# A change to a kernel

A Trainium2 kernel in raw Bass. Each change is traced through the code before it is run; then its result is given, and at the end why.

## The inputs

From the reference program:

~~~python
D_MODEL = 1024
BATCH = 1
SEQ = 128
DEPTH = 2
DEC_BATCH = 1
DEC_SEQ = 512
PAST_LEN = 128
GRID_W = 64
N_ATT_LAYERS = (DEPTH + 1) // 2
N_SSD_LAYERS = DEPTH // 2
EPS = 1e-6
MIX_W = D_MODEL
DA_HEADS = 4
DA_HD = 64
DA_QK_W = DA_HEADS * 2 * DA_HD
DA_V_W = DA_HEADS * 2 * DA_HD
POOL_W = MIX_W - DA_V_W
POOL_WINDOWS = (2, 4, 8, 16)
POOL_GROUPS = 4
POOL_GC = POOL_W // POOL_GROUPS
ATT_IN_W = 2 * DA_QK_W + DA_V_W + POOL_W
Q_BLOCK = 128
ROPE_THETA = 10000.0
ROPE_NF = DA_HD // 4
SSD_DI = 2 * D_MODEL
SSD_HEADDIM = 64
SSD_HEADS = SSD_DI // SSD_HEADDIM
SSD_GROUPS = 4
SSD_STATE = 128
SSD_CONV = 3
SSD_CHUNK = 128
SSD_XBC_W = SSD_DI + 2 * SSD_GROUPS * SSD_STATE
SSD_IN_W = SSD_DI + SSD_XBC_W + 2 * SSD_HEADS
D_FF = 2816
FFN_CONV = 3
kernel_name = "hybrid_diffusion_diffattn_pool_ssd_step"
~~~

The reference program's inputs, by name, type and shape:

~~~text
x_prompt: float32 [1, 128, 1024]
x_sample: float32 [1, 512, 1024]
cache_k: float32 [1, 1, 128, 4, 2, 64]
cache_v: float32 [1, 1, 128, 4, 128]
state_ssm_fwd: float32 [1, 1, 32, 64, 128]
state_ssm_bwd: float32 [1, 1, 32, 64, 128]
c: float32 [1, 1024]
c_ctx: float32 [1024]
ada_w: float32 [2, 1024, 6144]
ada_b: float32 [2, 6144]
norm_mix_g: float32 [2, 1024]
norm_ffn_g: float32 [2, 1024]
att_w_in: float32 [1, 1024, 2048]
att_lambda: float32 [1, 4, 64]
att_subln_g: float32 [1, 128]
pool_w: float32 [1, 4, 128, 128]
pool_scale: float32 [1, 512]
att_w_out: float32 [1, 1024, 1024]
ssd_w_in: float32 [1, 1024, 5184]
ssd_conv_w: float32 [1, 3, 3072]
ssd_conv_b: float32 [1, 3072]
ssd_dt_bias: float32 [1, 2, 32]
ssd_a_log: float32 [1, 2, 32]
ssd_d: float32 [1, 32]
ssd_norm_g: float32 [1, 2048]
ssd_w_out: float32 [1, 2048, 1024]
ffn_w_up: float32 [2, 1024, 5632]
ffn_conv_w: float32 [2, 3, 5632]
ffn_conv_b: float32 [2, 5632]
ffn_w_down: float32 [2, 2816, 1024]
final_norm_g: float32 [1024]
~~~

## The kernel

This version passes the check below. Parts that the changes do not touch are left out, as marked.

~~~python
import math
from contextlib import ExitStack
import numpy as np
import concourse.bass as bass
from concourse import mybir
F32 = mybir.dt.float32
F32R = mybir.dt.float32r
ALU = mybir.AluOpType
ACT = mybir.ActivationFunctionType
AXX = mybir.AxisListType.X
P = 128
D = 1024
# ... lines 13 to 18 left out
CHUNKS = 1 + NS // P
# ... lines 20 to 26 left out
GROUPS = 4
GH = 8
# ... lines 29 to 44 left out
PARAM_AT = {}
# ... lines 46 to 52 left out
def att_schedule():
    after = {}
    def put(t, q, *ev):
        after.setdefault((t, q), []).append(ev)
    for h in range(HEADS):
# ... lines 58 to 61 left out
        put(3 * h + 2, 3, "rotk", h)
        put(3 * h + 2, 3, "trk", h)
        put(b, 0, "trv", h)
        if h:
            put(b, 1, "ssO", h - 1)
        put(b, 1, "S", h, 0)
        put(b, 3, "S", h, 1)
        put(b, 3, "T", h, 0)
        if h:
            put(b, 3, "rbO", h - 1)
        put(b + 1, 1, "S", h, 2)
        put(b + 1, 1, "T", h, 1)
        put(b + 1, 1, "PV", h, 0)
        put(b + 1, 3, "S", h, 3)
        put(b + 1, 3, "T", h, 2)
        put(b + 1, 3, "PV", h, 1)
        put(b + 2, 1, "S", h, 4)
        put(b + 2, 1, "T", h, 3)
        put(b + 2, 1, "PV", h, 2)
        put(b + 2, 2, "T", h, 4)
        put(b + 2, 2, "PV", h, 3)
    put(15, 0, "PV", 3, 4)
    put(15, 1, "ssO", 3)
    put(15, 3, "rbO", 3)
    for g in range(3):
        put(13 + g, 2, "pool", g)
    put(15, 3, "pool", 3)
    out = []
    for t in range(16):
        for q in range(4):
            out.append(("mm", t, q))
            out += after.get((t, q), [])
# ... lines 94 to 97 left out
def uses_of(schedule, readers, expand):
    index, ends, count = {}, [], {"act": 0, "dve": 0}
    for ev in schedule:
        if ev[0] in readers:
            for key in expand(ev):
                index[key] = len(ends)
# ... lines 104 to 106 left out
    return index, ends
ATT_USE, ATT_END = uses_of(ATT, ATT_READER, lambda ev: [ev + (0,), ev + (1,)] if ev[0] == "S" else [ev])
def ssd_schedule():
    after = {}
    def put(e, q, *ev):
        after.setdefault((e, q), []).append(ev)
    for g in range(GROUPS):
        b = 10 * g
        put(b + 1, 1, "trB", g)
        for j in range(4):
# ... lines 117 to 136 stand in the diff
            out.append(("mm", e, q))
            out += sorted(after.pop((e, q), []), key=lambda ev: ev[1])
    for k in sorted(after):
        out += after[k]
    return out
SSD = ssd_schedule()
SSD_READER = {"trB": "act", "trx": "act", "init": "act", "csb": "dve", "csf": "dve", "cb": "dve", "yd": "dve",
              "yo": "dve", "yT": "dve", "stT": "act"}
SSD_USE, SSD_END = uses_of(
# ... lines 146 to 152 stand in the diff
    def __call__(self, instruction):
        instruction.then_inc(self.sem, 1)
        self.n += 1
    def wait(self):
        self.eng.wait_ge(self.sem, self.off + self.n)
    def turn(self, i, per):
# ... lines 159 to 162 left out
def bc(ap, at, n):
    shape = list(ap.shape)
    return ap.unsqueeze(at).broadcast_to(shape[:at] + [n] + shape[at:])
def build(nc, A, O):
    with ExitStack() as ctx:
        base = -(-nc.sbuf_base // 32) * 32
        top = [base]
        def at(name, shape, dt, offset):
            t = nc.alloc_sbuf_tensor_at(name, shape, dt, offset=offset)
            return t, offset + -(-4 * int(np.prod(shape[1:])) // 32) * 32
        def fixed(name, shape, dt=F32):
            t, top[0] = at(name, shape, dt, top[0])
            return t
        def phase(start, end=229344):
            here = [start]
            def alloc(name, shape, dt=F32):
                t, here[0] = at(name, shape, dt, here[0])
# ... lines 180 to 195 left out
        small = fixed("small", [P, 64])
# ... lines 197 to 202 left out
        y_hi, _ = at("y_hi", [P, 2 * KD, W], F32R, h_at)
# ... lines 204 to 206 left out
        yg, _ = at("yg", [P, 2 * KD, W], F32, g_at)
# ... lines 208 to 262 left out
        x_tok = [a(f"x_tok{i}", [P, CHUNKS, 512]) for i in range(2)]
        cx = a("cx", [P, W])
        R = a("R", [P, 2, GH, P])
        xdt = a("xdt", [P, 2, 512])
        xw = [a(f"xw{i}", [P, 512]) for i in range(2)]
# ... lines 268 to 274 left out
        dt, acs, dec, wst = (a(n, [P, CHUNKS, 64]) for n in ("dt", "acs", "dec", "wst"))
        a = phase(early_at, early_end)
        cbm = a("cbm", [P, 2, P])
        y1 = [a(f"y1_{i}", [P, 512]) for i in range(2)]
        eacs = a("eacs", [P, CHUNKS, 64])
        dt_x, dt_e, dt_s, dt_z, dt_p, da = (R[:, :, :, :].rearrange("p a b c -> p (a b c)")[:, i * 320:(i + 1) * 320]
# ... lines 281 to 284 left out
        scr_acs = nc.dram_tensor("scr_acs", (CHUNKS, 64, P), F32, kind="Internal").ap()
# ... lines 286 to 291 left out
        def sem(name):
            return ctx.enter_context(nc.semaphore(name))
        raw_in = [sem(f"raw_in{i}") for i in range(4)]
        ada0_in = [sem(f"ada0_in{i}") for i in range(5)]
        ada1_in = sem("ada1_in")
        consts_in, par_dma, x_dma, bcast_in, wdt_in, ones_done = (sem(n) for n in
                                                       ("consts_in", "par_dma", "x_dma", "bcast_in", "wdt_in", "ones_done"))
# ... lines 299 to 306 stand in the diff
        par_ps, par_done, svec_done, memset_done, xt_ps, xt_done, wdt_hi_done, lam_e = (sem(n) for n in (
            "par_ps", "par_done", "svec_done", "memset_done", "xt_ps", "xt_done", "wdt_hi_done", "lam_e"))
        abc_done, lam_s = sem("abc_done"), sem("lam_s")
        ada_mm, mod_done = sem("ada_mm"), sem("mod_done")
        sq_ready, ss_done, ms_done, root_done, diag_done, rb_done, t_done, h_hi_done, h_ready = (sem(n) for n in (
            "sq_ready", "ss_done", "ms_done", "root_done", "diag_done", "rb_done", "t_done", "h_hi_done", "h_ready"))
        att_mm, att_free_act, att_free_dve = sem("att_mm"), sem("att_free_act"), sem("att_free_dve")
        qkv_raw, q_roped, k_roped, v_done, smax, pexp, att_a = (sem(n) for n in (
            "qkv_raw", "q_roped", "k_roped", "v_done", "smax", "pexp", "att_a"))
        aT_done, o_copied, o_sqd, o_ms, o_root, o_dg, o_n, o_hi, pool_in, pool_y, pool_hi, g_ready = (sem(n) for n in (
            "aT_done", "o_copied", "o_sqd", "o_ms", "o_root", "o_dg", "o_n", "o_hi", "pool_in", "pool_y", "pool_hi",
            "mix_ready"))
        ffn_id, ffn_silu, hm_done, ffn_hi, f_ready = (sem(n) for n in ("ffn_id", "ffn_silu", "hm_done", "ffn_hi",
                                                                       "ffn_ready"))
        dt_mm, dt_xb, dt_exp, da_done, acs_mm, acs_done, tot_w, acs_exp, wst_done, acsT_ps, acsT_done = (
            sem(n) for n in ("dt_mm", "dt_xb", "dt_exp", "da_done", "acs_mm", "acs_done", "tot_w", "acs_exp",
                             "wst_done", "acsT_ps", "acsT_done"))
        ssd_mm, ssd_free_act, ssd_free_dve = sem("ssd_mm"), sem("ssd_free_act"), sem("ssd_free_dve")
        conv_id, conv_silu, zs_done, tok_done, xw_done, st_done, seg_done, seg_exp, cbm_done, W_done, y_done = (
            sem(n) for n in ("conv_id", "conv_silu", "zs_done", "tok_done", "xw_done", "st_done", "seg_done",
                             "seg_exp", "cbm_done", "W_done", "y_done"))
        st_copied, yg_done = sem("st_copied"), sem("yg_done")
        yn_hi, y_ready, y_sqd, y_ss, yr_ms, yr_root, yr_dg, yr_rb, yr_done = (sem(n) for n in (
            "yn_hi", "y_ready", "y_sqd", "y_ss", "yr_ms", "yr_root", "yr_dg", "yr_rb", "yr_done"))
        fin_ps, fin_y, so_x, da_read, pmat_in = sem("fin_ps"), sem("fin_y"), sem("so_x"), sem("da_read"), sem("pmat_in")
        y_stored = [sem("y_stored0"), sem("y_stored1")]
# ... lines 333 to 354 left out
        def ssd_end(key):
            who, n = SSD_END[SSD_USE[key]]
            return (ssd_free_act if who == "act" else ssd_free_dve), n
        def att_col(t):
            return (t % 3) * 512 + (t // 3) * P if t < 12 else 1536 + (t - 12) * P
        def ssd_tile(e):
            g, i = divmod(e, 10)
# ... lines 362 to 376 left out
        def _(sp):
# ... lines 378 to 426 left out
            sp.dma_start(lam_in[:, :, :], A["att_lambda"][0].partition_broadcast(P)).then_inc(bcast_in, 16)
# ... lines 428 to 431 left out
            sp.dma_start(d_bc[:, :], A["ssd_d"][0].partition_broadcast(P)).then_inc(bcast_in, 16)
# ... lines 433 to 445 left out
            sp.dma_start(inv_n[:, :], A["inv_n"][0].partition_broadcast(P)).then_inc(inv_in, 16)
            for h in range(2):
                sp.dma_start(v_tok[h][:, CHUNKS, :], A["cache_v"][0, 0, :, h, :]).then_inc((cv_dma0, cv_dma1)[h], 16)
            for t in range(4, 16):
# ... lines 450 to 452 left out
                if t % 3 == 2 and t < 14:
                    h = t // 3 - 1
                    sp.wait_ge(*att_end(("trv", h)))
                    sp.dma_start(O["new_cache_v"][0, 0, :, h, :], v_tok[h % 2][:, 0, :]).then_inc(v_stored, 16)
                    sp.wait_ge(*att_end(("trk", h)))
                    sp.dma_start(O["new_cache_k"][0, 0, :, h, :, :].rearrange("t c d -> t (c d)"), k_out[:, :]
                                 ).then_inc(k_stored, 16)
# ... lines 460 to 464 left out
            for t in range(16, 20):
# ... lines 466 to 468 left out
                if t == 17:
                    sp.wait_ge(*att_end(("trv", 3)))
                    sp.dma_start(O["new_cache_v"][0, 0, :, 3, :], v_tok[1][:, 0, :]).then_inc(v_stored, 16)
                    sp.wait_ge(*att_end(("trk", 3)))
                    sp.dma_start(O["new_cache_k"][0, 0, :, 3, :, :].rearrange("t c d -> t (c d)"), k_out[:, :]
                                 ).then_inc(k_stored, 16)
                if t > 16:
                    sp.wait_ge(pool_y, t - 16)
                    sp.dma_start(inv_n[:, :], A["inv_n"][t - 16].partition_broadcast(P)).then_inc(inv_in, 16)
            sp.wait_ge(g_ready, 8)
            sp.wait_ge(k_stored, 64)
            sp.wait_ge(v_stored, 64)
# ... lines 481 to 486 left out
            def ffn(l, t0):
                for p, (m0, n) in enumerate(PARTS):
# ... lines 489 to 512 left out
                    else:
                        with sp.Fori(0, n // 2) as i:
                            two_pairs(i)
                    down = first + 2 * n
                    with sp.Fori(0, 2) as i:
                        for j in range(4):
                            load(j, down + 4 * i + j, w_dn[l][:, m0:m0 + n, bass.ds((4 * i + j) * P, P)], n)
# ... lines 520 to 535 stand in the diff
                for d_, name in enumerate(("state_ssm_fwd", "state_ssm_bwd")):
                    src = A[name][0, 0, g * GH:(g + 1) * GH].rearrange("(q r) p n -> (r p) q n", r=2)
                    sp.dma_start(st_in[:, d_, :, :], src).then_inc(st_in_dma, 16)
            def state_stores(g):
                for d_, name in enumerate(("new_state_fwd", "new_state_bwd")):
# ... lines 541 to 546 stand in the diff
                    sp.wait_ge(acsT_done, 2)
                    sp.dma_start(scr_acs.rearrange("c h i -> h c i"),
                                 acsT.rearrange("p (c i) -> p c i", c=CHUNKS)).then_inc(acs_stored, 16)
# ... lines 550 to 569 stand in the diff
            with sp.Fori(1, 4) as i:
                for j in range(4):
                    load(j, T_O + 4 * i + j, w_so[:, (j % 2) * 8:(j % 2) * 8 + 8, bass.ds((2 * i + j // 2) * P, P)])
            ffn(1, T_F1)
            sp.wait_ge(f_ready, 2 * FT)
            sp.dma_start(fg_bc[:, :], A["final_norm_g"].partition_broadcast(P)).then_inc(fg_in, 16)
            for c in range(CHUNKS):
# ... lines 577 to 581 left out
            sp.wait_ge(k_stored, 64)
            sp.wait_ge(v_stored, 64)
            sp.wait_ge(st_stored, 128)
        @block.gpsimd
        def _(pool):
            nc.gpsimd.memset(ones[:, :], 1.0).then_inc(ones_done, 1)
            def split(j, t, i, k):
# ... lines 589 to 598 left out
                nc.gpsimd.tensor_tensor(w_lo[j % 2][:, 0:k, :], raw[j][:, 0:k, :], w_hi[j % 2][:, 0:k, :].bitcast(F32),
                                        ALU.subtract).then_inc(w_split, 1)
# ... lines 601 to 609 left out
        def _(pe):
            mm, tr = nc.tensor.matmul, nc.tensor.transpose
            def steps(t, slot, aslot, x_hi, x_lo, ks, k_of=lambda k: k, first=True, last=True, n=KD, ready=None):
                out = acc(aslot)
                for k in ks:
                    if ready is not None:
                        ready(k)
                    for i, (w, x) in enumerate(((w_hi, x_hi), (w_hi, x_lo), (w_lo, x_hi))):
                        for cols in HALVES:
                            ins = mm(out[:, cols], w[slot][:, k, :], x[:, k_of(k), cols],
# ... lines 620 to 845 left out
            for ev in SSD:
                kind = ev[0]
                if kind == "mm":
# ... lines 849 to 857 left out
                    if (e, q) == (0, 1):
                        pe.wait_ge(da_done, 1)
                        for c in range(CHUNKS):
                            for d_, m_ in enumerate((m_le, m_ge)):
                                mm(bank(4, 32, 64 * c + 32 * d_), m_, da3[:, c, 32 * d_:32 * d_ + 32], start=True,
                                   stop=True)
                        mm(bank(5, 320), ones[:, :], da, start=True, stop=True).then_inc(acs_mm, 1)
                    if (e, q) == (1, 0):
                        pe.wait_ge(acs_done, 1)
                        for c in range(CHUNKS):
                            ins = tr(ps[0:64, 512 * 6 + c * P:512 * 6 + (c + 1) * P] if c < 4 else
                                     ps[0:64, 512 * 7:512 * 7 + P], acs[:, c, :], ident)
# ... lines 870 to 872 left out
                    continue
                g = ev[1]
                if kind == "trB":
                    pe.wait_ge(conv_silu, 6 * g + 1)
                    for i in range(2):
# ... lines 878 to 881 left out
                        ins.then_inc(ssd_mm, 1)
                elif kind == "trx":
                    j = ev[2]
                    pe.wait_ge(conv_silu, 6 * g + 3 + j)
                    for i in range(2):
# ... lines 887 to 890 left out
                        ins.then_inc(ssd_mm, 1)
                elif kind == "init":
                    d_ = ev[2]
                    pe.wait_ge(st_in_dma, 32 * (g + 1))
# ... lines 895 to 897 left out
                    ins.then_inc(ssd_mm, 1)
                elif kind in ("csb", "csf"):
                    pe.wait_ge(xw_done, CS_AT[ev] + 1)
                    pe.wait_ge(*ssd_end(("trB", g, 1)))
                    b = ssd_begin(ev)
                    mm(bank(b), b_tok[g % 2][:, ev[2], :], xw[CS_AT[ev] % 2][:, :], start=True, stop=True
                       ).then_inc(ssd_mm, 1)
                elif kind == "cb":
                    pe.wait_ge(conv_silu, 6 * g + 2)
                    b = ssd_begin(ev)
                    cols = slice(chunk_col(ev[2]), chunk_col(ev[2]) + P)
# ... lines 909 to 921 stand in the diff
                    pe.wait_ge(st_done, CS_AT[("csb", g, 0) if c < 2 else ("csf", g, c - 1)] + 1)
                    cols = slice(chunk_col(c), chunk_col(c) + P)
                    for d_ in range(2):
                        b = ssd_begin(ev + (d_,))
                        src = st_f[c % 2][:, :] if d_ == 0 else st_b[:, c - 1, :]
                        mm(bank(b), cT[g % 2][:, cols], src, start=True, stop=True).then_inc(ssd_mm, 1)
                elif kind == "yT":
# ... lines 929 to 932 left out
                    ins.then_inc(ssd_mm, 1)
                elif kind == "stT":
                    pe.wait_ge(st_done, CS_AT[("csf", g, 0)] + 1)
                    for d_ in range(2):
# ... lines 937 to 939 left out
                        ins.then_inc(ssd_mm, 1)
            def so_acc(i, half, peeled):
                a_ = 2 * i + half
                for part in range(2):
# ... lines 944 to 951 left out
                    for k in range(KD):
# ... lines 953 to 955 left out
                        for i_, (w, x) in enumerate(((w_hi, y_hi), (w_hi, y_lo), (w_lo, y_hi))):
                            for cols in HALVES:
                                ins = mm(out[:, cols], w[part][:, k, :], x[:, kk, cols], start=kk == 0 and i_ == 0,
# ... lines 959 to 963 left out
            def y_sum(k):
                pe.wait_ge(y_sqd, k + 1)
                for c in range(CHUNKS):
                    ins = mm(bank(6, 1, c), sq[k % 2][:, chunk_col(c):chunk_col(c) + P], ones[:, 0:1],
                             start=k == 0 and c == 0, stop=k == 15 and c == 4, skip_group_check=True)
# ... lines 969 to 997 left out
        def _(act):
            A_ = nc.scalar.activation
            step = Steps(act, act_step)
            SCALE = HD ** -0.5
# ... lines 1002 to 1016 left out
            def norm(n):
                act.wait_ge(ms_done, n + 1)
                A_(small[:, 8:13], small[:, 0:5], ACT.Sqrt).then_inc(root_done, 1)
# ... lines 1020 to 1029 left out
            A_(a_bc[:, :], a_bc[:, :], ACT.Exp).then_inc(abc_done, 1)
            act.wait_ge(lam_s, 1)
            A_(small[:, 18:20], small[:, 16:18], ACT.Exp).then_inc(lam_e, 1)
# ... lines 1033 to 1035 left out
            for ev in ATT:
# ... lines 1037 to 1052 left out
                if kind == "trk":
                    h = ev[1]
                    b = att_wait(ev)
                    if h:
                        act.wait_ge(k_stored, 16 * h)
                    A_(kT[:, NP_ + NS:], bank(b, P, P), ACT.Copy)
                    A_(k_out[:, :], bank(b, P), ACT.Copy).then_inc(att_free_act, 1)
                elif kind == "trv":
                    h = ev[1]
                    b = att_wait(ev)
                    if h >= 2:
                        act.wait_ge(v_stored, 16 * (h - 1))
                    A_(v_tok[h % 2][:, 0:CHUNKS, :], bank(b, CHUNKS * P, 3 * P), ACT.Copy).then_inc(att_free_act, 1)
                elif kind == "S":
                    _, h, j = ev
                    n = 5 * h + j
                    for c in range(2):
# ... lines 1070 to 1075 left out
                        A_(prob[j % 2][:, c, 0:P if j == 0 else KEYS], src, ACT.Exp, bias=small[:, i:i + 1],
                           scale=SCALE, accum_out=small[:, i + 4:i + 5]).then_inc(att_free_act, 1)
# ... lines 1078 to 1093 left out
                elif kind == "ssO":
                    act.wait_ge(*att_end(ev))
                    A_(small[:, 40:45], small[:, 32:37], ACT.Sqrt).then_inc(o_root, 1)
# ... lines 1097 to 1116 left out
            def ffn(l, t0, a0):
                wc, bcol = PARAM_AT["ffn_conv_w"] + l * 132, PARAM_AT["ffn_conv_b"] + l * 44
                n_ = 2 * l + 1
                for p, (m0, n) in enumerate(PARTS):
                    tp, ap = t0 + 2 * m0 + 8 * p, a0 + 2 * m0 + 8 * p
                    f0 = FT * l + m0
                    def pair(i):
                        for half, buf in enumerate((cg, cv)):
# ... lines 1125 to 1133 left out
                            A_(buf[:, :], acc(half), ACT.Identity, bias=taps_of("", m + bcol),
                               scale=taps_of("", m + (wc + 44))).then_inc(ffn_id, 1)
# ... lines 1136 to 1157 left out
            step.wait()
            A_(dt_e, dt_e, ACT.Exp, scale=-1.0).then_inc(dt_exp, 1)
            act.wait_ge(tot_w, 1)
            A_(eacs[:, :, :], acs[:, :, :], ACT.Exp)
            A_(dec[:, :, :], dec[:, :, :], ACT.Exp)
            A_(wst[:, :, :], wst[:, :, :], ACT.Exp).then_inc(acs_exp, 1)
# ... lines 1164 to 1166 left out
            def ssd_wait(key):
                act.wait_ge(ssd_mm, SSD_USE[key] + 1)
                return 4 + SSD_USE[key] % 4
            def conv_row(name, i):
                return par[:, PARAM_AT[name] + i:PARAM_AT[name] + i + 1]
            def conv_buf(e):
                g, i = divmod(e, 10)
                return bT[g % 2] if i == 0 else cT[g % 2] if i == 1 else cx
            for ev in SSD:
                kind = ev[0]
                if kind == "mm":
                    _, e, q = ev
                    if q == 0:
                        continue
                    what, m = ssd_tile(e)
                    g, i = divmod(e, 10)
                    act.wait_ge(mm_done, T_E + e + 1)
                    if what == "z":
                        A_(yg[:, m, :], acc(e % 2), ACT.Silu).then_inc(acc_free_act, 1)
                        continue
                    if i < 2 and g >= 2:
                        act.wait_ge(y_done, 5 * (g - 1))
                    if i == 2 and g:
                        act.wait_ge(*ssd_end(("trx", g - 1, 3, 1)))
                    if i > 2:
                        act.wait_ge(*ssd_end(("trx", g, i - 3, 1)))
                    buf = conv_buf(e)
                    A_(buf[:, :], acc(e % 2), ACT.Identity, bias=conv_row("ssd_conv_b", m),
                       scale=conv_row("ssd_conv_w", 24 + m)).then_inc(conv_id, 1)
                    act.wait_ge(acc_free_dve, dve_accs(A_E + e))
                    A_(buf[:, :], buf[:, :], ACT.Silu).then_inc(conv_silu, 1)
                    continue
                g = ev[1]
                if kind in ("trB", "trx"):
                    for i in range(2):
                        b = ssd_wait(ev + (i,))
                        cs = slice(1, CHUNKS) if i == 0 else slice(0, 1)
                        dst = b_tok[g % 2][:, cs, :] if kind == "trB" else \
                            x_tok[g % 2][:, cs, ev[2] * P:(ev[2] + 1) * P]
                        if g >= 2 and i == 0 and (kind == "trB" or ev[2] == 0):
                            act.wait_ge(y_done, 5 * (g - 1))
                            act.wait_ge(st_done, CS_AT[("csf", g - 2, 3)] + 1)
                        A_(dst, bank(b, P * (4 if i == 0 else 1)).rearrange("p (c n) -> p c n", n=P), ACT.Copy
                           ).then_inc(ssd_free_act, 1)
                elif kind == "init":
                    d_ = ev[2]
                    b = ssd_wait(ev)
                    if g:
                        act.wait_ge(ssd_mm, SSD_USE[("yo", g - 1, 4, 1)] + 1)
# ... lines 1216 to 1223 stand in the diff
                        if g or d_:
                            act.wait_ge(st_stored, 16 * (2 * g + d_))
                        A_(st_out[:, :, :], bank(b).rearrange("p (q n) -> p q n", q=4), ACT.Copy
                           ).then_inc(ssd_free_act, 1)
            act.wait_ge(mm_done, T_E + 40)
            for k in range(16):
                act.wait_ge(*ssd_end(("yT", k // 4, 4)))
                A_(y_hi[:, k, :], yg[:, k, :], ACT.Copy, scale=pcol("ssd_norm_g", k)).then_inc(yn_hi, 1)
# ... lines 1232 to 1237 left out
            A_(small[:, 8:13], small[:, 0:5], ACT.Sqrt).then_inc(yr_root, 1)
# ... lines 1239 to 1247 left out
            A_(small[:, 8:13], small[:, 0:5], ACT.Sqrt).then_inc(root_done, 1)
        @block.vector
        def _(dve):
            tt, ts, stt, cp = nc.vector.tensor_tensor, nc.vector.tensor_scalar, nc.vector.scalar_tensor_tensor, \
# ... lines 1252 to 1257 left out
            def h_zeros():
# ... lines 1259 to 1261 left out
                step.wait()
            h_zeros()
            nc.vector.memset(small[:, 63:64], 0.0).then_inc(memset_done, 1)
            dve.wait_ge(par_ps, 1)
            step(cp(par[:, 0:512], bank(4)))
            step.wait()
            cp(par[:, 512:N_PARAM], bank(5, N_PARAM - 512)).then_inc(par_done, 1)
            def mod_evac(s):
                dve.wait_ge(ada_mm, s + 1)
                if isinstance(s, int):
                    dst, bias = mod[:, 2 * s:2 * s + 2, :], par[:, PARAM_AT["ada_b"] + 2 * s:PARAM_AT["ada_b"] + 2 * s + 2]
                else:
                    dst, bias = mod[:, bass.ds(2 * s, 2), :], par[:, bass.ds(2 * s + PARAM_AT["ada_b"], 2)]
                tt(dst, bank(6, 4).rearrange("p (a b) -> p a b", b=2), bc(bias, 2, 2), ALU.add).then_inc(mod_done, 1)
            def gains(n, after):
                dve.wait_ge(mod_done, after)
# ... lines 1278 to 1282 left out
            def inv_root(n):
                dve.wait_ge(ss_done, 8 * n + 8)
                ts(small[:, 0:5], bank(7, 5), 1.0 / D, EPS, ALU.mult, ALU.add).then_inc(ms_done, 1)
                dve.wait_ge(root_done, n + 1)
                step(nc.vector.reciprocal(small[:, 48:53], small[:, 8:13]))
                step.wait()
            def norm(n):
                inv_root(n)
                tt(diag[:, :, :], bc(ident, 1, CHUNKS), bc(small[:, 48:53], 2, P), ALU.mult).then_inc(diag_done, 1)
# ... lines 1292 to 1316 left out
            step.wait()
            step(nc.vector.tensor_reduce(small[:, 16:17], lam_in[:, 0, :], AXX, ALU.add))
            nc.vector.tensor_reduce(small[:, 17:18], lam_in[:, 2, :], AXX, ALU.add).then_inc(lam_s, 1)
# ... lines 1320 to 1323 left out
            step.wait()
# ... lines 1325 to 1329 left out
            step.wait()
            step(ts(small[:, 21:22], small[:, 20:21], -LAM_INIT, None, ALU.add))
            step.wait()
# ... lines 1333 to 1340 left out
            step.wait()
# ... lines 1342 to 1345 left out
            for ev in ATT:
                kind = ev[0]
                if kind == "mm":
# ... lines 1349 to 1353 left out
                    if t >= 12:
# ... lines 1355 to 1357 left out
                        if g:
                            step.wait()
# ... lines 1360 to 1363 left out
                        for d_ in range(g + 1):
# ... lines 1365 to 1370 left out
                            step.wait()
# ... lines 1372 to 1377 left out
                        step.wait()
# ... lines 1379 to 1383 left out
                if kind in ("rotq", "rotk"):
# ... lines 1385 to 1390 left out
                    step.wait()
                    tt(rtmp, bank(b), rope[:, 1, :], ALU.mult).then_inc(att_free_dve, 1)
                    step(tt(sam, sam, rope[:, 0, :], ALU.mult))
                    if kind == "rotq":
                        step(cp(qz[0:64, 0, 0:P], src[0:64, 0:P]))
                        step(cp(qz[64:128, 1, 0:P], src[64:128, 0:P]))
                        step.wait()
                        step(tt(qz[0:64, 0, P:], sam[0:64, :], rtmp[0:64, :], ALU.add))
                        step(tt(qz[64:128, 1, P:], sam[64:128, :], rtmp[64:128, :], ALU.add))
                        step.wait()
                        nc.vector.memset(small[:, 62:63], 0.0).then_inc(q_roped, 1)
                    else:
                        dve.wait_ge(att_mm, ATT_USE[("trk", h)] + 1)
                        step(cp(kT[:, 0:P], src[:, 0:P]))
                        step.wait()
                        step(tt(kT[:, P:P + NS], sam, rtmp, ALU.add))
                        step.wait()
                        nc.vector.memset(small[:, 61:62], 0.0).then_inc(k_roped, 1)
                elif kind == "S":
                    _, h, j = ev
                    for c in range(2):
# ... lines 1412 to 1415 left out
                        step.wait()
                        ts(small[:, i:i + 1], small[:, 54 + c:55 + c], -HD ** -0.5, None, ALU.mult
                           ).then_inc(smax, 1)
                elif kind == "T":
# ... lines 1420 to 1424 left out
                    step.wait()
# ... lines 1426 to 1429 left out
                    step.wait()
# ... lines 1431 to 1434 left out
                elif kind == "ssO":
                    h = ev[1]
                    b = att_wait(ev)
                    ts(small[:, 32:37], bank(b, 5), 1.0 / P, EPS, ALU.mult, ALU.add).then_inc(att_free_dve, 1)
                    dve.wait_ge(o_root, h + 1)
                    step(nc.vector.reciprocal(small[:, 45:50], small[:, 40:45]))
                    step.wait()
# ... lines 1442 to 1445 left out
                elif kind == "rbO":
# ... lines 1447 to 1455 left out
                    tt(g_lo[:, h, :], o_nrm[:, :], f32(g_hi[:, h, :]), ALU.subtract).then_inc(g_ready, 1)
                elif kind == "pool":
# ... lines 1458 to 1464 left out
                    tt(g_lo[:, 4 + g, :], pmul[:, :], f32(g_hi[:, 4 + g, :]), ALU.subtract).then_inc(g_ready, 1)
# ... lines 1466 to 1487 left out
            def ffn(l, t0, a0):
                wc = PARAM_AT["ffn_conv_w"] + l * 132
                n_ = 2 * l + 1
                for p, (m0, n) in enumerate(PARTS):
# ... lines 1492 to 1497 left out
                    def pair(i):
                        for half, buf in enumerate((cg, cv)):
# ... lines 1500 to 1503 left out
                            step.wait()
# ... lines 1505 to 1516 left out
                        tt(col(g_lo, i), hm[:, :], f32(col(g_hi, i)), ALU.subtract).then_inc(f_ready, 1)
# ... lines 1518 to 1535 left out
            step.wait()
# ... lines 1537 to 1540 left out
            tt(c64(dt_x), c64(bank(7, 320)), bc(dtb_bc[:, :], 1, CHUNKS), ALU.add).then_inc(dt_xb, 1)
            dve.wait_ge(dt_exp, 1)
            def chain(ins):
                step(ins)
                step.wait()
            chain(ts(dt_s, dt_e, 2.0, None, ALU.add))
# ... lines 1547 to 1549 left out
            chain(ts(dt_p, dt_z, 1.0 / 17, 1.0 / 15, ALU.mult, ALU.add))
            for k in (13, 11, 9, 7, 5, 3, 1):
                chain(tt(dt_p, dt_p, dt_z, ALU.mult))
                chain(ts(dt_p, dt_p, 1.0 / k, None, ALU.add))
            chain(stt(dt_p, dt_p, 2.0, dt_s, ALU.mult, ALU.mult))
            chain(stt(dt[:, :, :], c64(dt_x), 0.0, c64(dt_p), ALU.max, ALU.add))
            tt(da3, dt[:, :, :], bc(a_bc[:, :], 1, CHUNKS), ALU.mult).then_inc(da_done, 1)
            dve.wait_ge(acs_mm, 1)
            cp(acs[:, :, :], c64(bank(4, 320))).then_inc(acs_done, 1)
            chain(cp(dec[:, :, :], c64(bank(5, 320))))
            dve.wait_ge(acs_done, 1)
            tt(wst[:, :, :], dec[:, :, :], acs[:, :, :], ALU.subtract).then_inc(tot_w, 1)
            dve.wait_ge(acs_exp, 1)
            step(tt(wst[:, :, :], wst[:, :, :], dt[:, :, :], ALU.mult))
            step.wait()
            nc.vector.memset(small[:, 60:61], 0.0).then_inc(da_read, 1)
            dve.wait_ge(acs_stored, 16)
            def ssd_wait(key):
                dve.wait_ge(ssd_mm, SSD_USE[key] + 1)
                return 4 + SSD_USE[key] % 4
# ... lines 1570 to 1575 stand in the diff
                if kind == "mm":
                    _, e, q = ev
                    what, m = ssd_tile(e)
                    if q == 0 or what == "z":
                        continue
                    g, i = divmod(e, 10)
# ... lines 1582 to 1584 left out
                    src = acc(e % 2)
                    row = PARAM_AT["ssd_conv_w"] + m
                    chain(stt(buf[:, 1:W], src[:, 0:W - 1], par[:, row:row + 1], buf[:, 1:W], ALU.mult, ALU.add))
                    stt(buf[:, 0:W - 1], src[:, 1:W], par[:, row + 48:row + 49], buf[:, 0:W - 1], ALU.mult, ALU.add
                        ).then_inc(acc_free_dve, 1)
                    continue
# ... lines 1591 to 1606 stand in the diff
                            dve.wait_ge(ssd_mm, SSD_USE[("stT", g - 1, 1)] + 1)
                        cp(st_p[:, d_, :], bank(b)).then_inc(ssd_free_dve, 1)
                        dve.wait_ge(*ssd_end(ev))
                        nc.vector.memset(small[:, 60:61], 0.0).then_inc(st_done, 1)
                    else:
                        old = st_f[c % 2][:, :] if d_ == 0 else st_b[:, c - 1, :]
                        new = st_f[(c + 1) % 2][:, :] if d_ == 0 else st_b[:, c - 2, :]
                        chain(tt(h64(st_tmp[:, :]), h64(old), per_head(dec, c, d_, g), ALU.mult))
                        tt(new, st_tmp[:, :], bank(b), ALU.add).then_inc(ssd_free_dve, 1)
                        dve.wait_ge(*ssd_end(ev))
# ... lines 1617 to 1644 stand in the diff
                    if c >= 2:
                        dve.wait_ge(ssd_mm, SSD_USE[("yT", g, c - 2)] + 1)
                    elif g:
                        dve.wait_ge(ssd_mm, SSD_USE[("yT", g - 1, 4)] + 1)
                    chain(tt(h64(y_), h64(xt), bc(d_bc[:, GH * g:GH * (g + 1)], 2, HD), ALU.mult))
                    b = ssd_wait(ev)
                    tt(y_, y_, bank(b), ALU.add).then_inc(ssd_free_dve, 1)
                    dve.wait_ge(*ssd_end(ev))
                    if c == 0:
                        nc.vector.memset(small[:, 60:61], 0.0).then_inc(y_done, 1)
                elif kind == "yo":
                    y_ = y1[c % 2][:, :]
                    for d_ in range(2):
                        b = ssd_wait(ev + (d_,))
                        tt(h64(y2[:, :]), h64(bank(b)), per_head(eacs, c, d_, g), ALU.mult).then_inc(ssd_free_dve, 1)
                        dve.wait_ge(*ssd_end(ev + (d_,)))
# ... lines 1661 to 1666 left out
                elif kind == "yT":
# ... lines 1668 to 1672 left out
            for k in range(16):
                dve.wait_ge(yn_hi, k + 1)
                dve.wait_ge(y_sqd, k + 1)
                stt(y_lo[:, k, :], yg[:, k, :], pcol("ssd_norm_g", k), f32(y_hi[:, k, :]), ALU.mult, ALU.subtract
                    ).then_inc(y_ready, 1)
            dve.wait_ge(y_ss, 16)
            ts(small[:, 0:5], bank(6, 5), 1.0 / DI, EPS, ALU.mult, ALU.add).then_inc(yr_ms, 1)
            dve.wait_ge(yr_root, 1)
            chain(nc.vector.reciprocal(small[:, 48:53], small[:, 8:13]))
            tt(diag[:, :, :], bc(ident, 1, CHUNKS), bc(small[:, 48:53], 2, P), ALU.mult).then_inc(yr_dg, 1)
# ... lines 1683 to 1685 left out
            step.wait()
# ... lines 1687 to 1712 left out
            dve.wait_ge(fg_in, 16)
# ... lines 1714 to 1745 left out
        for at, n in ((0, NP_), (NP_, NS)):
# ... lines 1747 to 1764 left out
~~~

## The check

Each version is built for the chip and then run in the instruction-level simulator with its race detector on. The run must end, and the outputs must be finite and agree with the reference within bounds. A version can fail by a data race, a semaphore race, a deadlock, NaN or inf, wrong values, a read of memory that it has not written, or a refusal by the build. The simulator fills memory that was never written with NaN and refuses most reads of bytes that still belong to an earlier tile.

## Change 1, to the kernel above

~~~diff
--- before.py
+++ after.py
@@ -117,20 +117,19 @@
             put(b + 3 + j, 0, "trx", g, j)
         put(b + 7, 0, "init", g, 0)
         put(b + 7, 0, "init", g, 1)
-        slots = [(b + 7 + (i // 2), 1 - (i + 1) % 2) for i in range(0, 40)]
-        seq = [("csb", g, 4), ("csb", g, 3), ("csb", g, 2), ("csb", g, 0)]
-        for i, ev in enumerate(seq):
-            put(*slots[1 + i], *ev)
-        for i, c in enumerate((0, 1, 2, 3, 4)):
-            at = 5 + 2 * i
+        slots = [(b + 7 + i // 2, i % 2) for i in range(0, 40)]
+        for i, c in enumerate((4, 3, 2, 0)):
+            put(*slots[i], "csb", g, c)
+        for c in range(CHUNKS):
+            at = 3 + 4 * c
             put(*slots[at], "cb", g, c)
             if c < 4:
                 put(*slots[at], "csf", g, c)
-            put(*slots[at + 1], "yd", g, c)
+            put(*slots[at + 2], "yd", g, c)
             if c:
-                put(*slots[at + 1], "yo", g, c)
-            put(*slots[at + 3], "yT", g, c)
-        put(*slots[16], "stT", g)
+                put(*slots[at + 3], "yo", g, c)
+            put(*slots[at + 5], "yT", g, c)
+        put(*slots[10], "stT", g)
     out = []
     for e in range(40):
         for q in range(2):
@@ -146,7 +145,12 @@
     SSD, SSD_READER,
     lambda ev: [ev + (0,), ev + (1,)] if ev[0] in ("trB", "trx", "yo", "stT") else [ev])
 G_AT = {ev: i + 1 for i, ev in enumerate(ev for ev in ATT if ev[0] in ("rbO", "pool"))}
-CS_AT = {ev: i for i, ev in enumerate(ev for ev in SSD if ev[0] in ("csb", "csf"))}
+SSD_TILE, _e = {}, 0
+for _ev in SSD:
+    _e = _ev[1] if _ev[0] == "mm" else _e
+    SSD_TILE[_ev] = _e
+CS_LIST = [ev for ev in SSD if ev[0] in ("csb", "csf")]
+CS_AT = {ev: i for i, ev in enumerate(CS_LIST)}
 class Steps:
     def __init__(self, eng, sem):
         self.eng, self.sem, self.n, self.off = eng, sem, 0, 0
@@ -299,8 +303,9 @@
         x_spilled, x_back, rope_in, ck_dma, cv_dma0, cv_dma1 = (sem(n) for n in (
             "x_spilled", "x_back", "rope_in", "ck_dma", "cv_dma0", "cv_dma1"))
         inv_in = sem("inv_in")
-        k_stored, v_stored, acs_stored, R_in, st_in_dma, st_stored, fg_in = (sem(n) for n in (
-            "k_stored", "v_stored", "acs_stored", "R_in", "st_in_dma", "st_stored", "fg_in"))
+        k_stored, v_stored, acs_stored, st_in_dma, st_stored, fg_in = (sem(n) for n in (
+            "k_stored", "v_stored", "acs_stored", "st_in_dma", "st_stored", "fg_in"))
+        R_in, R_used = [sem("R_in0"), sem("R_in1")], sem("R_used")
         w_hi_done, w_split, mm_done = sem("w_hi_done"), sem("w_split"), sem("mm_done")
         acc_free_dve, acc_free_act = sem("acc_free_dve"), sem("acc_free_act")
         dve_step, act_step = sem("dve_step"), sem("act_step")
@@ -520,16 +525,14 @@
             ffn(0, T_F0)
             sp.wait_ge(h_ready, 24)
             sp.dma_start(scr_x, xT[:, :, :]).then_inc(x_spilled, 16)
-            r_next = [0]
-            order = [(g, c) for g in range(GROUPS) for c in range(CHUNKS)]
-            def ssd_loads(upto):
-                while r_next[0] < upto:
-                    g, c = order[r_next[0]]
-                    if r_next[0]:
-                        sp.wait_ge(ssd_mm, SSD_USE[("yd",) + order[r_next[0] - 1]] + 1)
-                    src = scr_acs[c].rearrange("(a h) i -> a h i", a=2)[:, g * GH:(g + 1) * GH, :]
-                    sp.dma_start(R[:, :, :, :], src.partition_broadcast(P)).then_inc(R_in, 16)
-                    r_next[0] += 1
+            def row_loads(n, d_):
+                g, c = divmod(n, CHUNKS)
+                if n and d_ == 0:
+                    sp.wait_ge(R_used, n)
+                elif n:
+                    sp.wait_ge(ssd_mm, SSD_USE[("yd", (n - 1) // CHUNKS, (n - 1) % CHUNKS)] + 1)
+                src = scr_acs[c, 32 * d_ + g * GH:32 * d_ + (g + 1) * GH, :]
+                sp.dma_start(R[:, d_, :, :], src.partition_broadcast(P)).then_inc(R_in[d_], 16)
             def state_loads(g):
                 if g:
                     sp.wait_ge(ssd_mm, SSD_USE[("init", g - 1, 1)] + 1)
@@ -541,6 +544,18 @@
                     dst = O[name][0, 0, g * GH:(g + 1) * GH].rearrange("(q r) p n -> (r p) q n", r=2)
                     sp.wait_ge(*ssd_end(("stT", g, d_)))
                     sp.dma_start(dst, st_out[:, :, :]).then_inc(st_stored, 16)
+            def beside(tile):
+                for ev in SSD:
+                    if SSD_TILE[ev] != tile:
+                        continue
+                    if ev[0] == "init" and ev[2] == 1 and ev[1] + 1 < GROUPS:
+                        state_loads(ev[1] + 1)
+                    if ev[0] == "yd" and ev[1:] != (GROUPS - 1, CHUNKS - 1):
+                        for d_ in range(2):
+                            row_loads(CHUNKS * ev[1] + ev[2] + 1, d_)
+                    if ev[0] == "stT":
+                        state_stores(ev[1])
+            LEAD = 5
             for e in range(40):
                 load(e % 4, T_E + e, w_ssd[:, :, ssd_col(e):ssd_col(e) + P])
                 if e == 4:
@@ -550,20 +565,14 @@
                     sp.wait_ge(acs_stored, 16)
                     state_loads(0)
                     sp.wait_ge(da_read, 1)
-                    ssd_loads(1)
-                for g in range(GROUPS - 1):
-                    for i in range(4):
-                        if e == 10 * g + 13 + i:
-                            ssd_loads(5 * g + 2 + i)
-                    if e == 10 * g + 12:
-                        state_loads(g + 1)
-                    if e == 10 * g + 18:
-                        state_stores(g)
-                        ssd_loads(5 * (g + 1) + 1)
+                    row_loads(0, 0)
+                    row_loads(0, 1)
+                beside(e - LEAD)
             for t in range(4):
                 load(t, T_O + t, w_so[:, (t % 2) * 8:(t % 2) * 8 + 8, (t // 2) * P:(t // 2 + 1) * P])
-            ssd_loads(20)
-            state_stores(3)
+                beside(40 + t - LEAD)
+            for tile in range(40 + 4 - LEAD, max(SSD_TILE.values()) + 1):
+                beside(tile)
             sp.wait_ge(*ssd_end(("yT", 3, 4)))
             sp.wait_ge(st_stored, 128)
             sp.dma_start(xT[:, :, :], scr_x).then_inc(x_back, 16)
@@ -909,13 +918,13 @@
                     mm(bank(b, P), bT[g % 2][:, cols], cT[g % 2][:, cols], start=True, stop=True
                        ).then_inc(ssd_mm, 1)
                 elif kind == "yd":
-                    pe.wait_ge(W_done, 5 * g + ev[2] + 1)
                     b = ssd_begin(ev)
-                    for r in range(GH):
-                        for d_ in range(2):
+                    for d_ in range(2):
+                        pe.wait_ge(W_done, 2 * (CHUNKS * g + ev[2]) + d_ + 1)
+                        for r in range(GH):
                             ins = mm(bank(b, HD, r * HD), R[:, d_, r, :], xdt[:, d_, r * HD:(r + 1) * HD],
-                                     start=d_ == 0, stop=d_ == 1)
-                    ins.then_inc(ssd_mm, 1)
+                                     start=(d_, r) == (0, 0), stop=(d_, r) == (1, GH - 1), skip_group_check=True)
+                        ins.then_inc((R_used, ssd_mm)[d_], 1)
                 elif kind == "yo":
                     c = ev[2]
                     pe.wait_ge(*ssd_end(("init", g, 1)))
@@ -1216,8 +1225,15 @@
                     A_(st_f[1][:, :] if d_ == 0 else st_b[:, 3, :], bank(b), ACT.Copy).then_inc(ssd_free_act, 1)
                 elif kind == "cb":
                     n = 5 * g + ev[2]
-                    act.wait_ge(seg_done, n + 1)
-                    A_(R[:, :, :, :], R[:, :, :, :], ACT.Exp).then_inc(seg_exp, 1)
+                    c = ev[2]
+                    for d_ in range(2):
+                        act.wait_ge(R_in[d_], 16 * (n + 1))
+                        for r in range(GH):
+                            i = 32 * d_ + GH * g + r
+                            ins = A_(R[:, d_, r, :], R[:, d_, r, :], ACT.Relu, bias=acs[:, c, i:i + 1], scale=-1.0)
+                        step(ins)
+                        step.wait()
+                        A_(R[:, d_, :, :], R[:, d_, :, :], ACT.Exp, scale=-1.0).then_inc(seg_exp, 1)
                 elif kind == "stT":
                     for d_ in range(2):
                         b = ssd_wait(ev + (d_,))
@@ -1570,6 +1586,13 @@
             def per_head(t_, c, d_, g):
                 return bc(t_[:, c, 32 * d_ + GH * g:32 * d_ + GH * (g + 1)], 2, HD)
             h64 = lambda ap: ap.rearrange("p (r x) -> p r x", x=HD)
+            def weigh(ev):
+                kind, g, c = ev
+                i = CS_AT[ev]
+                if i >= 2:
+                    dve.wait_ge(ssd_mm, SSD_USE[CS_LIST[i - 2]] + 1)
+                tt(h64(xw[i % 2][:, :]), h64(x_tok[g % 2][:, c, :]), per_head(wst, c, 0 if kind == "csf" else 1, g),
+                   ALU.mult).then_inc(xw_done, 1)
             n_id = 0
             for ev in SSD:
                 kind = ev[0]
@@ -1591,16 +1614,17 @@
                 g = ev[1]
                 c = ev[2] if len(ev) > 2 else 0
                 xt = x_tok[g % 2][:, c, :]
-                if kind in ("csb", "csf"):
+                if kind == "init" and c == 0:
+                    dve.wait_ge(*ssd_end(("trx", g, 3, 1)))
+                    weigh(("csb", g, 4))
+                elif kind in ("csb", "csf"):
+                    if kind == "csb" and c == 4:
+                        dve.wait_ge(*ssd_end(("init", g, 1)))
                     d_ = 0 if kind == "csf" else 1
-                    i = CS_AT[ev]
-                    if kind == "csb" and c == 4:
-                        dve.wait_ge(*ssd_end(("trx", g, 3, 1)))
-                        dve.wait_ge(*ssd_end(("init", g, 1)))
-                    if i >= 2:
-                        prev = [k_ for k_, v_ in CS_AT.items() if v_ == i - 2][0]
-                        dve.wait_ge(ssd_mm, SSD_USE[prev] + 1)
-                    tt(h64(xw[i % 2][:, :]), h64(xt), per_head(wst, c, d_, g), ALU.mult).then_inc(xw_done, 1)
+                    if CS_LIST.index(ev) + 1 < len(CS_LIST):
+                        after = CS_LIST[CS_LIST.index(ev) + 1]
+                        if after[1] == g:
+                            weigh(after)
                     b = ssd_wait(ev)
                     if c == 0:
                         if g:
@@ -1617,28 +1641,19 @@
                         nc.vector.memset(small[:, 60:61], 0.0).then_inc(st_done, 1)
                 elif kind == "cb":
                     n = 5 * g + c
-                    dve.wait_ge(R_in, 16 * (n + 1))
-                    for d_ in range(2):
-                        for r in range(GH):
-                            i = 32 * d_ + GH * g + r
-                            ins = ts(R[:, d_, r, :], R[:, d_, r, :], acs[:, c, i:i + 1], 0.0, ALU.subtract, ALU.min)
-                            if (d_, r) != (1, GH - 1):
-                                step(ins)
-                            else:
-                                ins.then_inc(seg_done, 1)
                     b = ssd_wait(ev)
-                    step.wait()
+                    if n:
+                        dve.wait_ge(W_done, 2 * n)
                     tt(cbm[:, :, :], bc(bank(b, P), 1, 2), masks, ALU.mult).then_inc(ssd_free_dve, 1)
                     if n:
                         dve.wait_ge(ssd_mm, SSD_USE[("yd", g, c - 1) if c else ("yd", g - 1, 4)] + 1)
                     for d_ in range(2):
                         step(tt(h64(xdt[:, d_, :]), h64(xt), per_head(dt, c, d_, g), ALU.mult))
-                    dve.wait_ge(seg_exp, n + 1)
                     dve.wait_ge(*ssd_end(ev))
-                    step(tt(R[:, 0, :, :], R[:, 0, :, :], bc(cbm[:, 0, :], 1, GH), ALU.mult))
-                    step(tt(R[:, 1, :, :], R[:, 1, :, :], bc(cbm[:, 1, :], 1, GH), ALU.mult))
                     step.wait()
-                    nc.vector.memset(small[:, 60:61], 0.0).then_inc(W_done, 1)
+                    for d_ in range(2):
+                        dve.wait_ge(seg_exp, 2 * n + d_ + 1)
+                        tt(R[:, d_, :, :], R[:, d_, :, :], bc(cbm[:, d_, :], 1, GH), ALU.mult).then_inc(W_done, 1)
                 elif kind == "yd":
                     n = 5 * g + c
                     y_ = y1[c % 2][:, :]
~~~

### Trace

1. Hunks in order.
   - `ssd_schedule`: new places for `csb`, `cb`, `csf`, `yd`, `yo`, `yT`, `stT`; this moves every `SSD_USE` index and PSUM bank 4..7.
   - `SSD_TILE`, `CS_LIST`: new host tables.
   - Semaphores: `R_in` becomes two, `R_used` is added.
   - SP: `row_loads(n, d_)` loads one direction's half of `R`.
   - SP: `beside(tile)`, `LEAD = 5` replace the fixed issue points, tail included.
   - PE `yd`: direction outside, one start flag per bank, `R_used` then `ssd_mm`.
   - ACT `cb`: Relu with `acs` bias, then Exp, per half; `seg_exp` counts two per chunk.
   - DVE: `weigh` fills `xw` one event ahead, the first at `init`; `cb` loses the subtract/min and raises `W_done` twice.

2. Schedule. `slots[i]` is `(b + 7 + i//2, i % 2)`; the old `1 - (i+1) % 2` has the same values. With `at = 3 + 4c`:
   - csb 4 is at (b+7,0), csb 3 at (b+7,1), csb 2 at (b+8,0), csb 0 at (b+8,1).
   - c=0: cb and csf at (b+8,1), yd (b+9,1), yT slot 8 (b+11,0).
   - c=2: cb and csf slot 11 (b+12,1), yd 13, yo 14 (b+14,0), yT 16.
   - c=4: cb slot 19 (b+16,1), yd slot 21 (b+17,1), yo slot 22 (b+18,0), yT slot 24 (b+19,0).
   
   In the old schedule yo 4 stood at slot 14, (b+14,0), before the next group's init at (b+17,0). Now it stands one tile after it. Waits that cross groups need testing.

3. `yd` accumulation. Does one start flag suffice for eight 64-column strips? The Trainium skill's PSUM page says the first flag clears written bits over the whole bank in the quadrants written. The first matmul covers the clear; strips 1..7 of direction 0 overwrite where bits are clear, and direction 1 adds. All output 128 partitions. The sum is right, and `skip_group_check=True` covers the check of groups.

4. `R` halves. For n=1, d_=0: `sp.wait_ge(R_used, n)` needs PE's direction 0 matmuls of chunk 0; d_=1 waits `ssd_mm` of yd 0. ACT then waits `R_in[d_] >= 16*(n+1)`, one DMA in flight per semaphore, since the next load follows the `yd` that consumed this one. Relu to Exp crosses `step(ins); step.wait()`, Exp to DVE `seg_exp >= 2n+d_+1`, DVE to PE `W_done >= 2n+d_+1`. The chain is closed. The value is exp(-max(acs - R, 0)) = exp(min(R - acs, 0)), as before.

5. `cbm` and `xdt`. `cbm` is rewritten after `W_done >= 2n`, which is both multiplies of chunk n-1. `xdt` is rewritten after the previous `yd`'s `ssd_mm`. The `step.wait()` precedes the first `W_done`, so PE sees `xdt` complete. Closed.

6. `xw`. `CS_LIST` runs csb 4,3,2,0, csf 0,1,2,3 per group; csf 3 of g-1 is at (b+4,1), before csb 4 of g at (b+7,0), so groups do not mix here. `weigh` number i waits PE's number i-2. For i=0 it is issued at `init` c=0, after `trx` ended. For csb 3 it is issued inside the DVE event csb 4, after `dve.wait_ge(*ssd_end(("init", g, 1)))`. That placement matters in step 8.

7. Forward state in group 0: csf 2 (slot 11) writes `st_f[1]`, read by yo 1 (slot 10); its DVE add waits for a later matmul on PE, so PE order covers the reuse. csf 3 (slot 15) writes `st_f[0]` after yo 2 (slot 14). `stT` at slot 10 needs csb 0 and csf 0, both at slot 3, as it stores `st_p`. Loads: yd 0 is tile 9, so SP issues the next rows after load 14. Whether load 14 can lag rests partly on omitted `load` lines, but nothing printed makes it wait on cb 1 at tile 10. No fault is shown in group 0 up to there.

8. Boundary of groups 0 and 1 (b=10). Items after sorting by group:
   - (17,0): yT(0,3), init(1,0), init(1,1), csb(1,4).
   - (17,1): yd(0,4), csb(1,3).
   - (18,0): yo(0,4), csb(1,2).
   
   Can ACT serve init(1,0)? It runs `if g: act.wait_ge(ssd_mm, SSD_USE[("yo", g - 1, 4, 1)] + 1)`. `ssd_mm` rises in schedule order, so PE must first pass yd(0,4), csb(1,3) and both yo(0,4) matmuls.
   
   PE can do csb(1,4), if a bank is free: DVE weighed it at init. For csb(1,3) PE runs `pe.wait_ge(xw_done, CS_AT[ev] + 1)`, with CS_AT 9, so it needs `xw_done` 10. The tenth `weigh` is inside DVE's event csb(1,4), behind the wait for `ssd_end(("init", 1, 1))`. That end is ACT's `ssd_free_act` increment of the init copy, which sits behind the yo wait.
   
   The cycle: ACT init(1,0) waits for PE yo(0,4,1); PE csb(1,3), earlier in PE's queue, waits for DVE `weigh`; DVE waits for ACT init(1,1).

9. Could anything break the cycle? `xw_done` has one producer, `weigh`; by then it stands at 9 (eight of group 0 and csb(1,4)). `ssd_mm` could only reach the yo count through PE events in order. `ssd_free_act` could only reach init(1,1)'s count through ACT, which is in order and stuck at init(1,0). Sorting cannot lift yo(0,4): it is under another key, (18,0), while init is under (17,0). The `if g` guard is true for g=1.
   
   A second cycle is independent of `xw`: uses run init(1,1)=k, csb(1,4)=k+1, yd(0,4)=k+2, csb(1,3)=k+3, yo(0,4,0)=k+4. Bank `4 + use % 4` makes yo's first half reuse the bank of init(1,1), not yet read. The body of `ssd_begin` is left out, so this one is only supporting; step 8 rests on printed lines.

10. Remaining places. Tail: `beside` runs through the maximum tile, so every `stT` gets its stores; st_stored reaches 8 × 16 = 128. `beside` omits rows only after yd(3,4), so 20 loads are made per half. New operands: the ACT bias is a [P,1] SBUF slice and `R` is SBUF; legal. `state_loads(1)` waits init(0,1), which is early enough.

11. Ranking. The value and race checks on `R`, `cbm`, `xw` and the yd bank all closed. The one fault is certain on every schedule: moving yo 4 to slot 22 puts it behind the next group's init, whose ACT copy waits for it, while PE and DVE need that copy to go on. The forecast is that group 0 advances and the engines stop at tile 17 with a circular wait.

Verdict before the run: it deadlocks (chance of passing: 3 in 100).

### Result

The version deadlocked.

~~~text
DeadlockException: Deadlock detected!
simulate(): machine quiescent with 7 timeline(s) still parked — deadlock:
  Core 0: ACT waits for PE, PE waits for DVE, DVE waits for ACT.
  The program has branches, so an instruction said to be still to come may never run.
  Core 0: ACT is stuck at I-11366 (Activation, kernel.py:1225): ssd_mm (Sem198) is 55 and must be >= 58. PE I-6630 (Matmult, kernel.py:912) would add 1, but comes 1 instruction after I-6629, where PE is stuck; 124 more instructions would add to it.
  Core 0: PE is stuck at I-6629 (EventSemaphore, just before kernel.py:912): xw_done (Sem205) is 9 and must be >= 10. DVE I-13953 (TensorTensor, kernel.py:1594) would add 1, but comes 1 instruction after I-13952, where DVE is stuck; 22 more instructions would add to it.
  Core 0: DVE is stuck at I-13952 (EventSemaphore, just before kernel.py:1594): ssd_free_act (Sem199) is 24 and must be >= 26. ACT I-11366 (Activation, kernel.py:1225) would add 1, but ACT is stuck at it; 31 more instructions would add to it.
  Core 0: PL is stuck at I-1431 (TensorScalarPtr, kernel.py:605): mm_done (Sem134) is 110 and must be >= 111. PE I-6690 (Matmult, kernel.py:628) would add 1, but comes 55 instructions after I-6629, where PE is stuck; 53 more instructions would add to it.
  Core 0: SP is stuck at I-773 (DMACopy, kernel.py:423): w_split (Sem133) is 112 and must be >= 113. PL I-1435 (TensorTensor, kernel.py:608) adds 1 on each pass of its loop, and PL is stuck in that loop at I-1431; 7 more instructions would add to it.
~~~

## Trying a fix

Step 8 found this. ACT's init(1,0) wants ssd_mm 58, the count of yo(0,4,1); PE at csb(1,3) wants xw_done 10 from weigh; DVE wants ssd_free_act 26, the end of init(1,1). The setting line is at = 3 + 4 * c, which puts yo 4 in slot 22.

~~~diff
--- before.py
+++ after.py
@@ -122,5 +122,5 @@
             put(*slots[i], "csb", g, c)
         for c in range(CHUNKS):
-            at = 3 + 4 * c
+            at = 3 + 3 * c
             put(*slots[at], "cb", g, c)
             if c < 4:
~~~

Chunk 4 now has cb at slot 15, yd at 17, yo at 18 and yT at 20, so yo(g,4) precedes the next init, and the printed waits point backwards in SSD. The risk is tighter slots: yo(c-1) shares one with csf(c), but is put first, so st_f stays safe; yT(g,4) sorts before init(g+1). Left-out lines of ssd_begin and yT, and bank turns, keep some doubt. Chance of passing: 87 in 100.

The patched version passed the check.

The run confirms that with `at = 3 + 3 * c` the check ends without deadlock, race or wrong values; the patched version was not run on a chip. It cures the fault by restoring an order that the kept waits require. It gives up the four-slot spacing for three: `cb` of the next chunk now comes one slot after `yd` of a chunk instead of two. The other hunks passed only together. No other printed place had to be changed for the check to pass.

## Why change 1 failed

The deciding rule is in the code: in-order streams with circular semaphore waits. The same ACT wait stands in the passing kernel, where `yo` (0,4) in slot 14, (14,0), came before init(1,0) at (17,0) and so protected it. A chip would hang too; the Trainium skill's page on debugging hangs names unsatisfiable waits as a cause.

The trace in hindsight. The forecast was right, and step 8 decided it. Step 9's count of 9 for `xw_done` is confirmed.

Step 1 is false in "this moves every `SSD_USE` index": group 0's `trB` and `trx` keep indices 0 to 9, and its inits keep 10 and 11.

Step 9's second cycle rests on the left-out body of `ssd_begin`. Its arithmetic holds: uses 52 and 56 share a bank. It was not run as a separate failure, and the patched version lacks it, since yo(0,4) there precedes that init. Step 7's doubt about load 14 rested on omitted `load` lines; the stop at tile 17 shows that group 0 got past it.

To carry over. When a change moves events in a schedule shared by in-order engines, check each wait between events whose order changed, above all those that cross groups: the awaited event must stay ahead of the waiting one, or everything between them must be able to run without it. Count at the first group boundary, including operands now prepared one event ahead.
